# A change to a kernel

A Trainium2 kernel in raw Bass. Each change is traced through the code before it is run; then its result is given, and at the end why.

## The inputs

From the reference program:

~~~python
D_MODEL = 1024
BATCH = 1
SEQ = 512
DEPTH = 1
GRID_W = 64
CTX_LEN = 256
GLA_HEADS = 4
GLA_DK = 64
GLA_DV = 128
GLA_WIDTH = GLA_HEADS * GLA_DV
GATE_RANK = 16
GATE_NORMALIZER = 16.0
CHUNK = 64
POOL_WINDOWS = (2, 4, 8, 16)
POOL_GROUP = 128
POOL_WIDTH = POOL_GROUP * len(POOL_WINDOWS)
MIX_WIDTH = GLA_WIDTH + POOL_WIDTH
Q_COLS = GLA_HEADS * GLA_DK
K_COLS = GLA_HEADS * GLA_DK
V_COLS = GLA_WIDTH
G_COLS = GLA_WIDTH
A_COLS = 2 * GATE_RANK
P_COLS = POOL_WIDTH
OFF_K = Q_COLS
OFF_V = OFF_K + K_COLS
OFF_G = OFF_V + V_COLS
OFF_A = OFF_G + G_COLS
OFF_P = OFF_A + A_COLS
IN_COLS = OFF_P + P_COLS
N_GROUPS = 4
EXPERTS_PER_GROUP = 8
N_EXPERTS = N_GROUPS * EXPERTS_PER_GROUP
TOP_K_INNER = 2
D_EXPERT = 256
EPS = 1e-6
DEPTH_2 = 2
N_A_LAYERS = DEPTH_2 // 2
N_B_LAYERS = DEPTH_2 - N_A_LAYERS
GDN_HEADS = 8
GDN_DK = 128
GDN_DV = 128
GDN_KDIM = GDN_HEADS * GDN_DK
GDN_VDIM = GDN_HEADS * GDN_DV
QKV_DIM = 2 * GDN_KDIM + GDN_VDIM
CONV_WIDTH = 4
SB_HEADS = 8
def setup_inputs(seed=0):
    out = dict(first_inputs(seed))
    for name, value in second_inputs(seed + 1).items():
        if name != "x":
            out[name + "_2"] = value
    return out
def setup_inputs(seed=0):
    import zlib
    import numpy as np
    out = dict(_drawn_inputs(seed))
    spreads = {}
    factors = {'attn_norm_2': 5.377,
     'ffn_norm_2': 5.193,
     'gdn_o_gain_2': 8.0,
     'kv_norm_2': 23.134,
     'k_gain_2': 22.888,
     'sb_q_gain_2': 26.708}
    for name, (base, spread) in spreads.items():
        noise = np.random.default_rng([zlib.crc32(name.encode()), seed]).standard_normal(out[name].shape)
        drawn = base * np.exp(spread * noise) if base else spread * noise
        out[name] = __import__('jax').numpy.asarray(drawn.astype(out[name].dtype))
    for name, factor in factors.items():
        out[name] = (out[name] * factor).astype(out[name].dtype)
    return out
~~~

## The kernel

This version passes the check below. Parts that the changes do not touch are left out, as marked.

~~~python
from contextlib import ExitStack
import numpy as np
import concourse.bass as bass
from concourse import mybir
F32 = mybir.dt.float32
U8 = mybir.dt.uint8
F32R = mybir.dt.float32r
ALU = mybir.AluOpType
ACT = mybir.ActivationFunctionType
AX = mybir.AxisListType
P = 128
D = 1024
KT = D // P
T = 512
# ... lines 15 to 18 left out
SLOTS = 8
NEXP = 32
FF = 2816
FT = FF // P
HEADS = 8
# ... lines 24 to 26 left out
LEVELS = 6
# ... lines 28 to 37 left out
        self.at, n = {}, 0
# ... lines 39 to 88 left out
    blocks, at = [], {}
# ... lines 90 to 103 left out
def program(nc, xT, ctxT, stream, experts, small, params, heads8, wdec, table, windows, outT):
    with ExitStack() as ctx:
# ... lines 106 to 141 left out
        block_in = [kept_sem(f"block_in{s}") for s in range(SLOTS)]
# ... lines 143 to 199 left out
        def norm(name, src, dst, gain, shift=None, n=T, also=None, loads=None):
            with ExitStack() as st:
                sq = sb(name + "_sq", [P, KT, n], on=st)
                rs = sb(name + "_rs", [P, n], on=st)
                squared, summed, root, scaled = (sem(name + s) for s in ("_squared", "_summed", "_root", "_scaled"))
# ... lines 205 to 281 left out
        cs_zero, cs_ready, squared, summed, root, row_kept, mod_turned, mod_ready, gready = (
# ... lines 283 to 288 left out
        wd_zero, wd_in, wa_rounded, wa_split, w_rounded, w_split = (
# ... lines 290 to 296 left out
        with nc.Block() as block:
# ... lines 298 to 459 left out
            def _(act):
# ... lines 461 to 490 left out
                def keep(out, bank, scale=1.0, width=T, rows=slice(0, P)):
                    act.activation(out, ps[rows, bank, 0:width], ACT.Copy, scale=scale).then_inc(kept_act, 1)
# ... lines 493 to 683 left out
        with nc.Block() as block:
# ... lines 685 to 689 left out
            def _(pe):
# ... lines 691 to 731 left out
                def outputs(t):
                    bank = OUT_BANK[t]
                    pe.wait_ge(sc_kept, 2 * t + 2)
                    for n in range(2):
# ... lines 736 to 739 left out
                        for d in range(2):
                            for cc in range(2):
                                for h in (2 * n, 2 * n + 1):
# ... lines 743 to 745 left out
                                    pe.matmul(ps[:, bank + h % 2, o:o + 64],
                                              SS[r, 2 * d + h // 2, 4 + c if d == 0 else 11 - c, :],
                                              qb[r, 2 * d + h // 2, c * 64:(c + 1) * 64], start=False, stop=False,
                                              skip_group_check=True)
# ... lines 750 to 824 left out
            def _(act):
# ... lines 826 to 837 left out
                def root(n):
# ... lines 839 to 863 left out
            def _(ve):
# ... lines 865 to 884 left out
                def gate(t):
                    ve.wait_ge(o_sq, t + 1)
                    ve.scalar_tensor_tensor(oT[:, :, tile_of(t)], oT[:, :, tile_of(t)], col("gla"), gs[:, :, tile_of(t)],
                                            ALU.mult, ALU.mult).then_inc(o_gated, 1)
# ... lines 889 to 923 left out
        def fast_project_out(name, act_in, first_block, gate, next_block, meanwhile=None, places=None):
            with ExitStack() as st:
# ... lines 926 to 930 left out
                a_rounded, a_split, w_rounded, used, added = (
# ... lines 932 to 1020 left out
        one = sb("one", [P, 8, TT, 1], on=moe)
# ... lines 1022 to 1064 left out
        sg = sb("sg", [P, 2, 256], on=moe)
# ... lines 1066 to 1085 left out
        with nc.Block() as block:
# ... lines 1087 to 1167 left out
            def _(pe):
# ... lines 1169 to 1212 left out
                for b in range(TT):
                    m = pe.matmul(ps[:, 5, (b + 1) * NEXP:(TT + 1) * NEXP], ones,
                                  chosen[:, b:b + 1, :].to_broadcast([P, TT - b, NEXP]), start=False, stop=False,
                                  skip_group_check=True)
# ... lines 1217 to 1314 left out
            def _(act):
# ... lines 1316 to 1369 left out
                for x in (ab_hi, ab_lo):
                    act.activation(x[:, :, 8:32], tab[:, 0:KT * 24].rearrange("p (k n) -> p k n", k=KT), ACT.Copy,
                                   scale=0.0).then_inc(ab_rounded, 1)
# ... lines 1373 to 1434 left out
            def _(ve):
# ... lines 1436 to 1513 left out
                key, place, base, less, over_, more, upto_, beyond_by = (ex_[:, n, :] for n in range(8))
# ... lines 1515 to 1628 left out
        Z = sb("Z", [P, HEADS, T], on=gdn)
# ... lines 1630 to 1640 left out
        rs = sb("g_rs", [P, 2, 2, T], on=st)
# ... lines 1642 to 1644 left out
        relay, h_rounded, h_split, w_rounded, w_split = (
            sem(n) for n in ("g_relay", "g_h_rounded", "g_h_split", "g_w_rounded", "g_w_split"))
        merged, x_ready, squared_x, mean_sum, rooted_x, inverted_x, inv_out, fin_kept, scaled_x = (
# ... lines 1648 to 1651 left out
        def part(x, t, h):
# ... lines 1653 to 1657 left out
        with nc.Block() as block:
# ... lines 1659 to 1787 left out
            def _(act):
# ... lines 1789 to 1806 left out
                def round_x(t):
                    act.wait_ge(scaled_x, 8 * t + 8)
                    act.activation(inv_fin[:, t * P:(t + 1) * P], ps[:, 6 + t % 2, P:2 * P], ACT.Copy
                                   ).then_inc(fin_kept, 1)
                    for h in range(2):
                        act.activation(part(g_hi, t, h), part(hn, t, h), ACT.Copy).then_inc(h_rounded, 1)
# ... lines 1813 to 1874 left out
            def _(ve):
# ... lines 1876 to 1936 left out
                def one_turn(t, before, final):
                    def convolve(u, j):
                        ve.wait_ge(blocks_done, t * 8 + BG + place_of(u, j) + 1)
                        x, raw = head((Q, K, V)[j], t, u), ps[:, 4 * u + j, :]
                        for w in range(3, -1, -1):
                            tap = par[:, bass.ds((t * 2 + u) * 4 + PARAMS.at["conv"][0] + 32 * j + w, 1)]
                            late = 3 - w
# ... lines 1944 to 1996 left out
        with nc.Block() as block:
# ... lines 1998 to 2015 left out
            def _(pe):
# ... lines 2017 to 2054 left out
                def level(p, lv):
                    last = lv == LEVELS
# ... lines 2057 to 2067 left out
                    for u in range(2):
                        tT = tT2[:, p % 2, u, :]
                        pe.wait_ge(S["m_copy"][u], COPIES * p + (COPIES if last else 2 * lv))
# ... lines 2071 to 2102 left out
            def _(act):
                def exp_rows(p, u):
# ... lines 2105 to 2108 left out
                    act.activation(er[:, u, :], dm[:, u, :], ACT.Exp).then_inc(S["exprow"][u], 1)
                def exps(p, u):
                    act.wait_ge(S["diff"][u], 2 * p + 2)
                    act.activation(dm[:, u, :], dm[:, u, :], ACT.Exp).then_inc(S["expd"][u], 1)
# ... lines 2113 to 2132 left out
                def keep_result(p, u):
                    h = 2 * p + u
                    act.wait_ge(S["fin_done"][u], p + 1)
                    for n, keep in enumerate((V, K)):
                        act.activation(keep[:, h, :], ps[:, 4 * u + 2 + n, :], ACT.Copy).then_inc(S["fin_kept"][u], 1)
# ... lines 2138 to 2140 left out
                act.activation(flat(last_rs), flat(last_rs), ACT.Ln).then_inc(last_logs, 1)
                act.wait_ge(last_logs, 1)
                act.activation(flat(last_rs), flat(last_rs), ACT.Exp, scale=-0.5).then_inc(last_inverse, 1)
# ... lines 2144 to 2187 left out
            def _(ve):
# ... lines 2189 to 2247 left out
                for part in (difference, decays, read_products, first_level):
                    for u in range(2):
                        part(0, u)
# ... lines 2251 to 2298 left out
        eps_set, n_sum, n_root, n_inv, a_done, w_rounded, used, added = (
            sem(f"on_{n}") for n in ("eps_set", "sum", "root", "inv", "a_done", "w_rounded", "used", "added"))
        n_back, z_scaled, x_ready, x_rounded, x_split = (
            [sem(f"on_{n}{g}") for g in range(2)] for n in ("back", "z_scaled", "x_ready", "x_rounded", "x_split"))
# ... lines 2303 to 2308 left out
        t_places = (over("t_hhi", [P, KT, T], F32R, "St"), over("t_hlo", [P, KT, T], F32R, "Z"),
                    over("t_act", [P, FT, T], F32, "mix"), over("t_sq", [P, KT, T], F32, "hn"),
# ... lines 2311 to 2319 left out
        HT = T // 2
        x_first = (over("s_xhi", [P, 4, 4, HT], F32R, "St"), over("s_xlo", [P, 4, 4, HT], F32R, "Z"))
        x_more = over("s_xmore", [P, 4, 4, HT], F32R, "tab",
                      -(-(home["tab"] + 4 * TABLES["level"].start - 128) // 256) * 256 + 128 - home["tab"])
        x_last = over("s_xlast", [P, 2, 4, HT], F32R, "St", 18432)
        s_w = (over("s_wfirst", [P, 4, 2, 512], F32R, "hn"), over("s_wlast", [P, 3, 2, 512], F32R, "KD"))
        x_raw = (over("s_xraw", [P, 4, 4, HT], F32, "Z"), over("s_xlraw", [P, 2, 4, HT], F32, "St", 18432),
                 over("s_xmraw", [P, 4, 4, HT], F32, "tab",
                      -(-(home["tab"] + 4 * TABLES["level"].start - 128) // 256) * 256 + 128 - home["tab"]))
        s_raw = (over("s_wfraw", [P, 4, 2, 512], F32, "hn"), over("s_wlraw", [P, 3, 2, 512], F32, "KD"))
        d_w = over("d_w", [P, 2, 2, 1024], F32R, "hn")
        s_v = over("s_v", [P, 3, HT], F32, "mix", 4 * FT * T)
        def feed_forward(layer, came_used, came):
            act_, rs, a_hi, a_lo = (t_places[n] for n in (2, 4, 5, 6))
            sg = hctx[:, :, :].rearrange("p (a b) t -> p a (b t)", b=2)
# ... lines 2335 to 2353 stand in the diff
                return s_w[0][:, o, rest, :] if o < 4 else s_w[1][:, o - 4, rest, :]
            def x_hi(o):
                return x_first[0][:, o, :, :] if o < 4 else x_more[:, o - 4, :, :]
            def x_lo(o):
                return x_first[1][:, o, :, :] if o < 4 else x_last[:, o - 4, :, :] if o < 6 else x_more[:, 3, :, :]
            def x_of(o):
                return x_raw[0][:, o, :, :] if o < 4 else x_raw[1][:, o - 4, :, :] if o < 6 else x_raw[2][:, 3, :, :]
            def raw_w(o):
                return s_raw[0][:, o, 1, :] if o < 4 else s_raw[1][:, o - 4, 1, :]
            def out_of(p, o):
                return ps[:, 4 - 4 * (p % 2) + BANKS[o], 0:HT]
            def block(n, which, i):
                b = B0 + 2 * n + which
                return b % SLOTS, at(16 * (b // SLOTS + 1), i, 4)
            def weights(n, which, half):
                return ring[:, (B0 + 2 * n + which) % SLOTS, half * 512:(half + 1) * 512]
            def tensor(pe):
# ... lines 2371 to 2407 stand in the diff
                    pe.wait_ge(a_split, f + 1)
                    for n in PLACES:
                        if f == 0:
                            pe.wait_ge(act_ready, 4 + (FT - 1 if n >= 4 else FT))
                        c = slice(n * P, (n + 1) * P)
                        m = three(pe, ps[:, n, :], d_w[:, f % 2, 0, c], d_w[:, f % 2, 1, c],
                                  a_hi[:, f % 2, :], a_lo[:, f % 2, :], f == 0, f == FT - 1)
                        if f == FT - 1:
                            m.then_inc(last_row, 1)
                    if f < FT - 1:
                        m.then_inc(row_done, 1)
            def round_down(act, f):
# ... lines 2420 to 2426 stand in the diff
            def rest_of_down(ve, f):
                ve.wait_ge(w_rounded, 7 * FT + f + 1)
                ve.tensor_tensor(d_w[:, f % 2, 1, :], ring[:, (B1 + f) % SLOTS, :], d_w[:, f % 2, 0, :].bitcast(F32),
                                 ALU.subtract).then_inc(blocks_done, 1)
            def round_row(act, f):
# ... lines 2432 to 2438 stand in the diff
                ve.wait_ge(act_ready, 4 + f + 1)
                ve.tensor_tensor(act_[:, f, :], act_[:, f, :], rs[:, :], ALU.mult).then_inc(u_scaled, 1)
            def rest_of_row(ve, f):
                ve.wait_ge(a_rounded, f + 1)
# ... lines 2443 to 2449 stand in the diff
                act.activation(raw_of(k), res[:, k, :].rearrange("p (h t) -> p h t", h=2), ACT.Copy, scale=gain
                               ).then_inc(x_ready, 1)
                if k < 4:
                    act.activation(x_hi(0)[:, k, :], res[:, k, 0:HT], ACT.Copy, scale=gain).then_inc(x_rounded, 1)
            def square_tile(act, k):
# ... lines 2455 to 2524 stand in the diff
                    if f + 1 < FT and f + 1 >= 2:
                        round_down(act, f + 1)
            def gpsimd(pool):
                pool.wait_ge(squared, 1)
                for k in range(1, KT):
                    pool.wait_ge(squared, k + 1)
                    if k > 1:
                        pool.wait_ge(added_up, k - 1)
                    pool.tensor_tensor(sg[:, 0, :], sg[:, 0, :], sg[:, 1 + (k - 1) % 3, :], ALU.add
                                       ).then_inc(added_up, 1)
            def form_x(ve, out, one, two, part):
                ve.tensor_tensor(x_of(out)[:, part, :], x_of(one)[:, part, :], x_of(two)[:, part, :], ALU.subtract).then_inc(x_formed, 1)
            def rest_of_x(ve, o, rounded, part=slice(0, 4)):
                ve.wait_ge(x_rounded, rounded)
# ... lines 2539 to 2569 stand in the diff
                    m.then_inc(blocks_done, 2)
# ... lines 2571 to 2684 stand in the diff
                        rest_of_row(ve, f)
                        if f + 1 < FT:
                            scale_row(ve, f + 1)
                    if f + 1 < FT and f + 1 >= 2:
                        rest_of_down(ve, f + 1)
                for n, place in enumerate(PLACES):
                    ve.wait_ge(last_row, n + 1)
                    ve.tensor_tensor(res[:, place, :], ps[:, place, :], res[:, place, :], ALU.add
                                     ).then_inc(added, 1)
                    if beside is not None and n:
# ... lines 2695 to 2697 left out
        def last_heads(row_done, last_row, came):
            (copied, squared, summed, mean_read, rooted, inverted, normed, v_kept, h_rounded, h_split, w_rounded,
             used) = (sem(f"sb_{n}") for n in ("copied", "squared", "summed", "mean_read", "rooted", "inverted",
                                               "normed", "v_kept", "h_rounded", "h_split", "w_rounded", "used"))
# ... lines 2702 to 2719 left out
            def tensor(pe):
# ... lines 2721 to 2726 left out
                for n in range(TILES):
# ... lines 2728 to 2735 left out
                    x_hi, x_lo = (h_hi, h_lo) if n < HEADS else (kv_hi, kv_lo)
                    for i, k in enumerate(PLACES if n == 0 else range(KT)):
# ... lines 2738 to 2740 left out
                        m = three(pe, bank(n), w_hi[:, n % 2, c], w_lo[:, n % 2, c],
                                  x_hi[:, k, :], x_lo[:, k, :], i == 0, i == KT - 1)
# ... lines 2743 to 2756 left out
            def gpsimd(pool):
                pool.wait_ge(blocks_done, B2)
                for n in range(2):
                    pool.wait_ge(w_rounded, n + 1)
# ... lines 2761 to 2768 left out
            def round_block(act, n):
                s = (B2 + n) % SLOTS
                act.wait_ge(block_in[s], 16 * ((B2 + n) // SLOTS + 1))
                if n == 0:
                    act.wait_ge(row_done, FT - 1)
                if n == 1:
                    act.wait_ge(last_row, KT)
                act.activation(w_hi[:, n % 2, :], ring[:, s, :], ACT.Copy).then_inc(w_rounded, 1)
            def round_tile(act, n):
                k = PLACES[n]
                act.wait_ge(came, n + 1)
                act.activation(h_hi[:, k, :], res[:, k, :], ACT.Copy, scale=col("attn", KT + k)).then_inc(h_rounded, 1)
            def scalar(act):
# ... lines 2782 to 2785 left out
                def root(n):
                    act.wait_ge(mean_read, n + 1)
                    act.activation(roots[n % 8], roots[n % 8], ACT.Sqrt).then_inc(rooted, 1)
# ... lines 2789 to 2794 left out
                for n in range(BLOCKS):
# ... lines 2796 to 2808 left out
                    if n == 5:
                        act.wait_ge(x_column, 2)
                        act.activation(x_inv[:, :, 0], x_inv[:, :, 0], ACT.Sqrt).then_inc(x_rooted, 1)
# ... lines 2812 to 2814 left out
                for n in range(0, 8, 2):
                    act.activation(mix[:, n, :], ps[:, n, :], ACT.Copy, scale=x_inv[:, n // 2, :]).then_inc(v_kept, 1)
# ... lines 2817 to 2821 left out
            def vector(ve):
# ... lines 2823 to 2839 left out
                def rest_of_block(n):
                    ve.wait_ge(w_rounded, n + 1)
                    ve.tensor_tensor(w_lo[:, n % 2, :], ring[:, (B2 + n) % SLOTS, :], w_hi[:, n % 2, :].bitcast(F32),
                                     ALU.subtract).then_inc(blocks_done, 1)
                def normalise(n):
                    dst, gain = (Q, col("qgain")) if n < HEADS else (K, col("kgain"))
                    ve.wait_ge(rooted, n + 1)
                    ve.reciprocal(roots[n % 8], roots[n % 8]).then_inc(inverted, 1)
# ... lines 2848 to 2852 left out
                for n in range(BLOCKS):
# ... lines 2854 to 2860 left out
                    if n == 6:
                        ve.wait_ge(x_rooted, 1)
                        ve.reciprocal(x_inv[:, :, 0], x_inv[:, :, 0]).then_inc(x_rooted, 1)
# ... lines 2864 to 2880 left out
        with nc.Block() as block:
# ... lines 2882 to 2885 left out
            def _(pe):
# ... lines 2887 to 2935 left out
                for n in range(KT):
                    pe.wait_ge(blocks_done, BGO + n + 1)
                    for k in range(KT):
                        c = slice(k * P, (k + 1) * P)
                        if n == 0:
                            pe.wait_ge(x_split[k // 4], TT)
# ... lines 2942 to 2947 left out
            def _(ve):
# ... lines 2949 to 2963 left out
                def invert(n):
                    rows = slice(32 * n, 32 * n + 8)
                    ve.wait_ge(n_root, n + 1)
                    ve.reciprocal(nrm[rows, :], nrm[rows, :]).then_inc(n_inv, 1)
                def scale_z(n, g):
                    ve.wait_ge(n_back[g], n + 1)
                    if n:
                        ve.wait_ge(x_ready[g], n)
                    ve.scalar_tensor_tensor(tz[:, hs(g), :], Z[:, hs(g), chunk(n)], col("ogain"),
                                            four_heads(ps[:, 6 + g, :]), ALU.mult, ALU.mult).then_inc(z_scaled[g], 1)
                def rest_of_block(n):
                    ve.wait_ge(w_rounded, n + 1)
# ... lines 2976 to 2991 left out
                last = TT - 1
                rest_of_block(0)
                invert(last)
                for g in range(2):
                    scale_z(last, g)
                    ve.wait_ge(z_scaled[g], last + 1)
                    ve.wait_ge(o_kept2[g], last + 1)
                    ve.tensor_tensor(Q[:, hs(g), chunk(last)], Q[:, hs(g), chunk(last)], tz[:, hs(g), :], ALU.mult
                                     ).then_inc(x_ready[g], 1)
                for g in range(2):
                    ve.wait_ge(x_rounded[g], last + 1)
                    ve.tensor_tensor(a_lo[:, hs(g), chunk(last)], Q[:, hs(g), chunk(last)],
                                     a_hi[:, hs(g), chunk(last)].bitcast(F32), ALU.subtract).then_inc(x_split[g], 1)
# ... lines 3005 to 3014 left out
            def _(pool):
                for n in range(TT - 1):
                    for g in range(2):
# ... lines 3018 to 3020 left out
                        pool.tensor_tensor(x, x, tz[:, hs(g), :], ALU.mult).then_inc(x_ready[g], 1)
# ... lines 3022 to 3028 left out
            def _(act):
# ... lines 3030 to 3035 left out
                def round_x(n):
                    for g in range(2):
                        act.wait_ge(x_ready[g], n + 1)
                        act.activation(a_hi[:, hs(g), chunk(n)], Q[:, hs(g), chunk(n)], ACT.Copy
                                       ).then_inc(x_rounded[g], 1)
# ... lines 3041 to 3083 left out
        with nc.Block() as block:
            @block.tensor
            def _(pe):
                def scores(h):
# ... lines 3088 to 3090 left out
                    for a in range(TT):
                        own = slice(a * P, (a + 1) * P)
                        pe.matmul(z[:, own], K[:, h, own], Q[:, h, own], start=a == 0, stop=False,
                                  skip_group_check=True)
                        if a < TT - 1:
                            at, wide = SIDE[a]
                            pe.matmul(z[:, at:at + wide], K[:, h, own], Q[:, h, T - wide:T], start=a < 2, stop=False,
                                      skip_group_check=True)
# ... lines 3099 to 3120 left out
                def values(h):
# ... lines 3122 to 3125 left out
                    for a in range(TT):
                        own = slice(a * P, (a + 1) * P)
                        m = pe.matmul(out[:, own], V[:, a, h, :], att[:, h % 2, own], start=a == 0, stop=False,
                                      skip_group_check=True)
# ... lines 3130 to 3143 left out
            def _(act):
# ... lines 3145 to 3155 left out
                def weights(h):
                    act.wait_ge(rest_done, h + 1)
                    if h >= 2:
                        act.wait_ge(o_done, h - 1)
                    act.activation(att[:, h % 2, :], packed_ps(h), ACT.Exp).then_inc(att_done, 1)
                def keep(h):
                    act.wait_ge(o_done, h + 1)
                    act.activation(Q[:, h, :], ps[:, 6 + h % 2, :], ACT.Copy).then_inc(o_kept, 1)
# ... lines 3164 to 3194 left out
        a_rounded, a_split, w_rounded, used, added, stored = (
# ... lines 3196 to 3309 left out
~~~

## The check

Each version is built for the chip and then run in the instruction-level simulator with its race detector on. The run must end, and the outputs must be finite and agree with the reference within bounds. A version can fail by a data race, a semaphore race, a deadlock, NaN or inf, wrong values, a read of memory that it has not written, or a refusal by the build. The simulator fills memory that was never written with NaN and refuses most reads of bytes that still belong to an earlier tile. The race detector takes semaphore waits and drains, with what follows from them, as order. Queue order serves between TensorE's matmuls and transposes, except in the row-tile case below; on another engine it does not order a compute instruction's write after an earlier compute instruction's read, whatever the distance. It also counts as data races, when nothing orders them, two engines on one PSUM bank and 32-partition quadrant, reads included; two matmuls from different row tiles of one tiling mode into one bank and quadrant; and two Pool instructions in which different Q7 cores both read or both write the same 16 partitions, the cores being counted from each operand's start partition. A wait on an engine's compute instruction covers its earlier compute instructions. Most reads of SBUF or PSUM bytes last written under another tensor's name are refused, padding included.

## Change 1, to the kernel above

~~~diff
--- before.py
+++ after.py
@@ -2335,19 +2335,22 @@
             B0 = STREAM[f"gu{layer}"].start
             B1 = STREAM[f"down{layer}"].start
             names = ("x_ready", "x_formed", "x_rounded", "x_split", "squared", "added_up", "summed", "root",
-                     "formed", "w_rounded", "w_split", "product", "p_copied", "v_made", "u_made", "g_made",
+                     "formed", "w_rounded", "w_split", "product", "moved", "kept", "u_made",
                      "g_scaled", "silu", "u_scaled", "act_ready", "a_rounded", "a_split", "row_done", "last_row",
                      "added")
             (x_ready, x_formed, x_rounded, x_split, squared, added_up, summed, root,
-             formed, w_rounded, w_split, product, p_copied, v_made, u_made, g_made,
+             formed, w_rounded, w_split, product, moved, kept, u_made,
              g_scaled, silu_done, u_scaled, act_ready, a_rounded, a_split, row_done, last_row,
              added) = (sem(f"ff_{n}{layer}") for n in names)
             TURN = 4
             turns = (FT - 2) // TURN
-            A11, A21S, S2, S3, A12, S4, A22 = range(7)
-            BANKS = (0, 1, 2, 3, 0, 1, 3)
-            X_SPLIT = (1, 4, 5, 6, 7, 8, 9)
-            p1, q_sum, w_sum = (s_v[:, n, :] for n in range(3))
+            A11, S2, S3, S1, A12, S4, A22 = range(7)
+            B11, T2, T3, T1, B21, B22, T4 = range(7)
+            BANKS = (0, 1, 3, 2, 0, 2, 3)
+            ROUNDED = (1, 4, 2, 3, 5, 6, 7)
+            def done(p, o):
+                return max(7 * p, 1) if o == 0 else 7 * p + 7 + (p < FT - 1) if o == 6 else 7 * p + 1 + o
+            X_SPLIT = (1, 4, 6, 7, 8, 9, 10)
             def at(count, i, each):
                 return count if i is None else i * (TURN * each) + count
             def w_of(o, rest):
@@ -2371,37 +2374,42 @@
                 def times(p, o, i=None):
                     if o == 0:
                         pe.wait_ge(act_ready, at(p + 3, i, 1))
-                    if o in (0, 1):
-                        pe.wait_ge(w_split, at(6 * p + o + 1, i, 6))
-                    if o == 2:
+                        pe.wait_ge(w_split, at(6 * p + 1, i, 6))
+                    if o == 1:
                         pe.wait_ge(w_split, at(6 * p + 5, i, 6))
-                    if o == 4:
-                        pe.wait_ge(p_copied, at(p + 1, i, 1))
+                        pe.wait_ge(moved, at(2 * p + 1, i, 2))
+                    if o == 3:
+                        pe.wait_ge(moved, at(2 * p + 2, i, 2))
                     if o == 5:
                         pe.wait_ge(w_split, at(6 * p + 6, i, 6))
-                        pe.wait_ge(v_made, at(2 * p + 2, i, 2))
+                        pe.wait_ge(u_made, at(2 * p + 1, i, 2))
                     if o == 6:
                         pe.wait_ge(blocks_done, at(B0 + 2 * p + 2, i, 2))
-                        pe.wait_ge(u_made, at(2 * p + 1, i, 2))
                     for k in range(4):
                         c = slice(k * P, (k + 1) * P)
                         for last, w, x in ((0, 0, x_hi(o)), (0, 1, x_hi(o)), (1, 0, x_lo(o))):
-                            m = pe.matmul(out_of(p, o), w_of(o, w)[:, c], x[:, k, :], start=k == 0 and o < 4 and w < 1
-                                          and not last, stop=k == 3 and last == 1, skip_group_check=o >= 4)
+                            m = pe.matmul(out_of(p, o), w_of(o, w)[:, c], x[:, k, :], start=k == 0 and o in (0, 2) and w < 1
+                                          and not last, stop=k == 3 and last == 1, skip_group_check=o not in (0, 2))
                     m.then_inc(product, 1)
-                for o in range(7):
+                def one_pair(p, i=None):
+                    for o in range(1, 6):
+                        times(p, o, i)
+                    times(p + 1, 0, i)
+                    times(p, 6, i)
+                for o in range(6):
                     pe.wait_ge(x_split, X_SPLIT[o])
                     times(0, o)
-                    if o == 1:
+                    if o == 4:
                         pe.wait_ge(added_up, KT - 1)
                         pe.matmul(ps[:, 3, :], ones, sg[:, 0, :], start=True, stop=True).then_inc(summed, 1)
+                times(1, 0)
+                pe.wait_ge(x_split, X_SPLIT[6])
+                times(0, 6)
+                pe.wait_ge(root, 1)
                 with pe.Fori(0, turns) as i:
                     for q in range(TURN):
-                        if q == 0:
-                            pe.wait_ge(root, 1)
-                        for o in range(7):
-                            times(1 + q, o, i)
-                for o in range(7):
+                        one_pair(1 + q, i)
+                for o in range(1, 7):
                     times(FT - 1, o)
                 for f in range(FT):
                     pe.wait_ge(blocks_done, B1 + f + 1)
@@ -2420,7 +2428,7 @@
                 b = B1 + f
                 act.wait_ge(block_in[b % SLOTS], 16 * (b // SLOTS + 1))
                 if f < 2:
-                    act.wait_ge(product, 7 * (FT - 1) + 2 * f + 2)
+                    act.wait_ge(product, done(FT - 1, 1 if f == 0 else 3))
                 else:
                     act.wait_ge(row_done, f - 1)
                 act.activation(d_w[:, f % 2, 0, :], ring[:, b % SLOTS, :], ACT.Copy).then_inc(w_rounded, 1)
@@ -2432,7 +2440,7 @@
                 if f >= 2:
                     act.wait_ge(row_done, f - 1)
                 else:
-                    act.wait_ge(product, 7 * (FT - 1) + S4 + 1)
+                    act.wait_ge(product, done(FT - 1, S4))
                 act.wait_ge(u_scaled, f + 1)
                 act.activation(a_hi[:, f % 2, :], act_[:, f, :], ACT.Copy).then_inc(a_rounded, 1)
             def scale_row(ve, f):
@@ -2443,7 +2451,7 @@
                 ve.tensor_tensor(a_lo[:, f % 2, :], act_[:, f, :], a_hi[:, f % 2, :].bitcast(F32),
                                  ALU.subtract).then_inc(a_split, 1)
             def raw_of(k):
-                return x_raw[0][:, 0:4:3, k, :] if k < 4 else x_raw[1][:, 0:2, k - 4, :]
+                return x_raw[0][:, 0:3:2, k, :] if k < 4 else x_raw[1][:, 0:2, k - 4, :]
             def scale_tile(act, k):
                 act.wait_ge(came, k + 1)
                 gain = col("ffn", 8 * layer + k)
@@ -2455,70 +2463,94 @@
                 if k >= 4:
                     act.wait_ge(added_up, k - 3)
                 act.activation(sg[:, k and 1 + (k - 1) % 3, :], res[:, k, :], ACT.Square).then_inc(squared, 1)
+            def round_x(act, o, formed_, part=slice(0, 4)):
+                act.wait_ge(x_formed, formed_)
+                act.activation(x_hi(o)[:, part, :], x_of(o)[:, part, :], ACT.Copy).then_inc(x_rounded, 1)
             def scalar_beside(act, n):
                 scale_tile(act, n)
                 square_tile(act, n)
+                if n == 3:
+                    for o in (A11, S3, S1, S2):
+                        round_w(act, 0, o)
+                if n == 4:
+                    round_x(act, T1, 1)
+                if n == 5:
+                    round_x(act, T2, 2, slice(0, 2))
+                    round_x(act, T3, 4, slice(0, 2))
             def round_w(act, n, o, i=None):
                 if o == A11:
                     act.wait_ge(block_in[block(n, 0, i)[0]], block(n, 0, i)[1])
-                if o in (A21S, S2, S3, S4):
-                    act.wait_ge(formed, at(4 * n + (A21S, S2, S3, S4).index(o) + 1, i, 4))
+                if o in (S3, S1, S2, S4):
+                    act.wait_ge(formed, at(4 * n + (S3, S1, S2, S4).index(o) + 1, i, 4))
                 if o in (A11, A12, A22) and n:
-                    act.wait_ge(product, at(7 * (n - 1) + o + 1, i, 7))
+                    act.wait_ge(product, at(done(n - 1, o), i, 7))
                 src = {A11: weights(n, 0, 0), A12: weights(n, 0, 1), A22: weights(n, 1, 1)}.get(o)
-                act.activation(w_of(o, 0), raw_w(o) if src is None else src, ACT.Copy
-                               ).then_inc(w_rounded, 1)
-            def copy_first(act, p, i=None):
-                act.wait_ge(product, at(7 * p + 1, i, 7))
-                act.activation(p1, out_of(p, 0), ACT.Copy).then_inc(p_copied, 1)
+                act.activation(w_of(o, 0), raw_w(o) if src is None else src, ACT.Copy).then_inc(w_rounded, 1)
+            def start_second(act, p, i=None):
+                act.wait_ge(product, at(done(p, 0), i, 7))
+                act.activation(out_of(p, 1), out_of(p, 0), ACT.Copy).then_inc(moved, 1)
+            def start_third(act, p, i=None):
+                act.wait_ge(product, at(done(p, 1), i, 7))
+                act.activation(out_of(p, 3), out_of(p, 1), ACT.Copy).then_inc(moved, 1)
+            def keep(act, p, o, i=None):
+                to = s_v[:, p % 2, :] if o == 1 else s_v[:, 2, :]
+                act.wait_ge(product, at(done(p, o), i, 7))
+                act.activation(to, out_of(p, o), ACT.Copy).then_inc(kept, 1)
             def gate(act, p, i=None):
                 act.wait_ge(g_scaled, at(2 * p + 2, i, 2))
                 act.activation(sg[:, p % 4, :], sg[:, p % 4, :], ACT.Silu).then_inc(silu_done, 1)
             def scalar(act):
-                def round_x(o, formed_, part=slice(0, 4)):
-                    act.wait_ge(x_formed, formed_)
-                    act.activation(x_hi(o)[:, part, :], x_of(o)[:, part, :], ACT.Copy
-                                   ).then_inc(x_rounded, 1)
-                def one_pair(p, i=None):
-                    copy_first(act, p, i)
-                    for o in range(5):
+                def one_pair(p, i=None, late=False):
+                    start_third(act, p, i)
+                    keep(act, p, 1, i)
+                    round_w(act, p + 1, A11, i)
+                    keep(act, p, 2, i)
+                    for o in (S3, S1, S2, A12):
                         round_w(act, p + 1, o, i)
-                    gate(act, p, i)
-                    for o in range(5, 7):
-                        round_w(act, p + 1, o, i)
-                for o in range(4):
-                    round_w(act, 0, o)
-                round_x(1, 1)
+                    if not late:
+                        gate(act, p, i)
+                    round_w(act, p + 1, S4, i)
+                    start_second(act, p + 1, i)
+                    round_w(act, p + 1, A22, i)
+                    if late:
+                        gate(act, p, i)
                 scalar_beside(act, KT - 2)
-                round_x(2, 2, slice(0, 3))
+                round_x(act, T2, 5, slice(2, 3))
                 scale_tile(act, KT - 1)
-                round_x(2, 5, slice(3, 4))
+                start_second(act, 0)
+                round_x(act, T2, 7, slice(3, 4))
+                square_tile(act, KT - 1)
+                round_x(act, T3, 9, slice(2, 4))
                 act.wait_ge(came_used, KT)
-                round_w(act, 0, 4)
-                square_tile(act, KT - 1)
-                round_x(3, 7)
-                copy_first(act, 0)
-                round_w(act, 0, 5)
-                round_x(4, 7)
-                round_w(act, 0, 6)
-                round_x(5, 7)
+                round_w(act, 0, A12)
+                round_x(act, B21, 9)
+                round_w(act, 0, S4)
+                start_third(act, 0)
+                keep(act, 0, 1)
+                round_x(act, B22, 9)
+                keep(act, 0, 2)
+                round_w(act, 0, A22)
+                round_x(act, T4, 9)
                 act.wait_ge(root, 1)
-                act.activation(rs[:, :], rs[:, :], ACT.Sqrt).then_inc(root, 1)
-                round_x(6, 7)
-                for o in range(5):
+                act.activation(rs[:, :], rs[:, :], ACT.Ln).then_inc(root, 1)
+                act.wait_ge(root, 2)
+                act.activation(rs[:, :], rs[:, :], ACT.Exp, scale=-0.5).then_inc(root, 1)
+                for o in (A11, S3, S1, S2, A12, S4):
                     round_w(act, 1, o)
+                start_second(act, 1)
+                round_w(act, 1, A22)
                 gate(act, 0)
-                for o in range(5, 7):
-                    round_w(act, 1, o)
                 with act.Fori(0, turns) as i:
                     for q in range(TURN):
                         one_pair(1 + q, i)
-                copy_first(act, FT - 1)
+                start_third(act, FT - 1)
+                keep(act, FT - 1, 1)
+                keep(act, FT - 1, 2)
                 for f in range(2):
                     round_down(act, f)
+                gate(act, FT - 1)
                 for f in range(2):
                     round_row(act, f)
-                gate(act, FT - 1)
                 for f in range(1, FT):
                     if f >= 2:
                         round_row(act, f)
@@ -2539,31 +2571,24 @@
                 ve.tensor_tensor(x_lo(o)[:, part, :], x_of(o)[:, part, :],
                                  x_hi(o)[:, part, :].bitcast(F32), ALU.subtract).then_inc(x_split, 1)
             def form(ve, n, o, i=None):
-                place = raw_w(o)
-                if o == A21S:
+                if n:
+                    ve.wait_ge(product, at(done(n - 1, o), i, 7))
+                if o == S3:
                     s, v = block(n, 1, i)
                     ve.wait_ge(block_in[s], v)
-                    if n:
-                        ve.wait_ge(product, at(7 * (n - 1) + A21S + 1, i, 7))
+                    one, two, op = weights(n, 0, 0), weights(n, 1, 0), ALU.subtract
+                if o == S1:
                     one, two, op = weights(n, 1, 0), weights(n, 1, 1), ALU.add
                 if o == S2:
-                    ve.wait_ge(formed, at(4 * n + 1, i, 4))
-                    if n:
-                        ve.wait_ge(product, at(7 * (n - 1) + S2 + 1, i, 7))
-                    one, two, op = raw_w(A21S), weights(n, 0, 0), ALU.subtract
-                if o == S3:
-                    if n:
-                        ve.wait_ge(product, at(7 * (n - 1) + S3 + 1, i, 7))
-                    one, two, op = weights(n, 0, 0), weights(n, 1, 0), ALU.subtract
+                    ve.wait_ge(formed, at(4 * n + 2, i, 4))
+                    one, two, op = raw_w(S1), weights(n, 0, 0), ALU.subtract
                 if o == S4:
-                    ve.wait_ge(formed, at(4 * n + 2, i, 4))
-                    if n:
-                        ve.wait_ge(product, at(7 * (n - 1) + S4 + 1, i, 7))
+                    ve.wait_ge(formed, at(4 * n + 3, i, 4))
                     one, two, op = weights(n, 0, 1), raw_w(S2), ALU.subtract
-                ve.tensor_tensor(place, one, two, op).then_inc(formed, 1)
+                ve.tensor_tensor(raw_w(o), one, two, op).then_inc(formed, 1)
             def rest_of_w(ve, n, o, i=None):
                 src = {A11: weights(n, 0, 0), A12: weights(n, 0, 1), A22: weights(n, 1, 1)}.get(o)
-                ve.wait_ge(w_rounded, at(7 * n + o + 1, i, 7))
+                ve.wait_ge(w_rounded, at(7 * n + ROUNDED[o], i, 7))
                 m = ve.tensor_tensor(w_of(o, 1), raw_w(o) if src is None else src,
                                      w_of(o, 0).bitcast(F32), ALU.subtract)
                 if o == A22:
@@ -2571,114 +2596,130 @@
                 else:
                     m.then_inc(w_split, 1)
             def vector_beside(ve, n):
+                if n == 3:
+                    s, v = block(0, 0, None)
+                    ve.wait_ge(block_in[s], v)
+                    for o in (S3, S1, S2):
+                        form(ve, 0, o)
+                    for o in (A11, S3, S1):
+                        rest_of_w(ve, 0, o)
                 if n == 4:
                     ve.wait_ge(x_ready, 4)
-                    form_x(ve, 1, 3, 0, slice(0, 4))
-                    rest_of_x(ve, 0, 4)
-                if n == KT - 3:
-                    s, v = block(0, 0, None)
-                    ve.wait_ge(block_in[s], v)
-                    for o in (A21S, S2, S3):
-                        form(ve, 0, o)
-                    for o in (A11, A21S, S3):
-                        rest_of_w(ve, 0, o)
-                if n == KT - 2:
-                    ve.wait_ge(x_ready, KT - 1)
+                    form_x(ve, T1, T3, B11, slice(0, 4))
+                    rest_of_x(ve, B11, 4)
+                if n == 5:
+                    part = slice(0, 2)
+                    ve.wait_ge(x_ready, 6)
                     ve.wait_ge(x_formed, 1)
-                    form_x(ve, 2, 5, 1, slice(0, 3))
-                    form_x(ve, 3, 5, 3, slice(0, 3))
+                    form_x(ve, T2, B22, T1, part)
                     ve.wait_ge(x_formed, 2)
-                    form_x(ve, 6, 4, 2, slice(0, 3))
-                    rest_of_x(ve, 1, 5, slice(0, 3))
-                    rest_of_x(ve, 2, 6, slice(0, 3))
+                    form_x(ve, T4, B21, T2, part)
+                    form_x(ve, T3, B22, T3, part)
+                    rest_of_x(ve, T2, 6, part)
+                if n == 6:
+                    part = slice(2, 3)
+                    ve.wait_ge(x_ready, 7)
+                    form_x(ve, T2, B22, T1, part)
+                    ve.wait_ge(x_formed, 5)
+                    form_x(ve, T4, B21, T2, part)
+                    rest_of_x(ve, T2, 8, part)
             def vector(ve, beside=None):
                 def row_of(p, i, a, b):
                     return act_[:, p, a:b] if i is None else flat(act_[:, bass.ds(i * TURN + p, 1), a:b])
-                def first_sums(p, i=None):
-                    ve.wait_ge(p_copied, at(p + 1, i, 1))
-                    ve.wait_ge(product, at(7 * p + 3, i, 7))
-                    ve.tensor_tensor(q_sum, p1, out_of(p, 2), ALU.add).then_inc(v_made, 1)
-                    ve.wait_ge(v_made, at(2 * p + 1, i, 2))
-                    ve.tensor_tensor(w_sum, q_sum, out_of(p, 1), ALU.add).then_inc(v_made, 1)
                 def up_late(p, i=None):
-                    ve.wait_ge(v_made, at(2 * p + 2, i, 2))
-                    ve.wait_ge(product, at(7 * p + 4, i, 7))
-                    ve.tensor_tensor(row_of(p, i, HT, T), w_sum, out_of(p, 3), ALU.add).then_inc(u_made, 1)
+                    ve.wait_ge(product, at(done(p, 3), i, 7))
+                    ve.wait_ge(kept, at(2 * p + 2, i, 2))
+                    ve.tensor_tensor(row_of(p, i, HT, T), s_v[:, 2, :], out_of(p, 3), ALU.add).then_inc(u_made, 1)
                 def gate_early(p, i=None):
-                    ve.wait_ge(product, at(7 * p + 5, i, 7))
+                    ve.wait_ge(product, at(done(p, 4), i, 7))
                     ve.tensor_tensor(sg[:, p % 4, 0:HT], out_of(p, 0), rs[:, 0:HT], ALU.mult).then_inc(g_scaled, 1)
                 def gate_late(p, i=None):
-                    ve.wait_ge(product, at(7 * p + 6, i, 7))
-                    ve.tensor_tensor(sg[:, p % 4, HT:T], q_sum, out_of(p, 1), ALU.add).then_inc(g_made, 1)
-                    ve.wait_ge(g_made, at(p + 1, i, 1))
-                    ve.tensor_tensor(sg[:, p % 4, HT:T], sg[:, p % 4, HT:T], rs[:, HT:T], ALU.mult
-                                     ).then_inc(g_scaled, 1)
+                    ve.wait_ge(product, at(done(p, 5), i, 7))
+                    ve.tensor_tensor(sg[:, p % 4, HT:T], out_of(p, 5), rs[:, HT:T], ALU.mult).then_inc(g_scaled, 1)
                 def up_early(p, i=None):
-                    ve.wait_ge(product, at(7 * p + 7, i, 7))
-                    ve.tensor_tensor(row_of(p, i, 0, HT), q_sum, out_of(p, 3), ALU.add).then_inc(u_made, 1)
+                    ve.wait_ge(product, at(done(p, 6), i, 7))
+                    ve.tensor_tensor(row_of(p, i, 0, HT), s_v[:, p % 2, :], out_of(p, 6), ALU.add).then_inc(u_made, 1)
                 def gated(p, i=None):
                     ve.wait_ge(u_made, at(2 * p + 2, i, 2))
                     ve.wait_ge(silu_done, at(p + 1, i, 1))
                     ve.tensor_tensor(row_of(p, i, 0, T), row_of(p, i, 0, T), sg[:, p % 4, :], ALU.mult
                                      ).then_inc(act_ready, 1)
-                def one_pair(p, i=None):
+                def one_pair(p, i=None, late=False):
                     rest_of_w(ve, p + 1, A11, i)
-                    form(ve, p + 1, A21S, i)
-                    first_sums(p, i)
-                    form(ve, p + 1, S2, i)
-                    rest_of_w(ve, p + 1, A21S, i)
-                    up_late(p, i)
                     form(ve, p + 1, S3, i)
                     rest_of_w(ve, p + 1, S3, i)
-                    gate_early(p, i)
+                    up_late(p, i)
+                    form(ve, p + 1, S1, i)
+                    form(ve, p + 1, S2, i)
+                    rest_of_w(ve, p + 1, S1, i)
+                    if not late:
+                        gate_early(p, i)
                     rest_of_w(ve, p + 1, A12, i)
-                    gate_late(p, i)
+                    if not late:
+                        gate_late(p, i)
                     form(ve, p + 1, S4, i)
                     rest_of_w(ve, p + 1, S2, i)
                     rest_of_w(ve, p + 1, S4, i)
                     up_early(p, i)
                     rest_of_w(ve, p + 1, A22, i)
+                    if late:
+                        ve.wait_ge(root, 3)
+                        gate_early(p, i)
+                        gate_late(p, i)
                     gated(p, i)
                 ve.sem_inc(act_ready, 4)
-                last = slice(3, 4)
+                last, half = slice(3, 4), slice(2, 4)
+                form(ve, 0, S4)
+                rest_of_w(ve, 0, A12)
+                rest_of_w(ve, 0, S2)
                 ve.wait_ge(x_ready, KT)
-                form_x(ve, 2, 5, 1, last)
-                ve.wait_ge(x_formed, 5)
-                form_x(ve, 6, 4, 2, last)
-                rest_of_x(ve, 1, 5, last)
-                rest_of_x(ve, 2, 7, last)
-                form_x(ve, 3, 5, 3, last)
-                rest_of_w(ve, 0, A12)
-                form(ve, 0, S4)
-                rest_of_w(ve, 0, S2)
-                rest_of_x(ve, 3, 8)
+                form_x(ve, T2, B22, T1, last)
+                ve.wait_ge(x_formed, 7)
+                form_x(ve, T4, B21, T2, last)
+                rest_of_x(ve, T2, 9, last)
+                form_x(ve, T3, B22, T3, half)
+                rest_of_x(ve, T3, 7, slice(0, 2))
+                rest_of_x(ve, T3, 10, half)
+                rest_of_x(ve, T1, 5)
+                rest_of_x(ve, B21, 11)
                 rest_of_w(ve, 0, S4)
-                rest_of_x(ve, 4, 9)
+                rest_of_x(ve, B22, 12)
+                up_late(0)
+                rest_of_w(ve, 0, A22)
+                rest_of_x(ve, T4, 13)
                 ve.wait_ge(summed, 1)
                 ve.tensor_scalar(rs[:, :], ps[:, 3, :], 1.0 / D, EPS, ALU.mult, ALU.add).then_inc(root, 1)
-                rest_of_w(ve, 0, A22)
-                rest_of_x(ve, 5, 10)
-                rest_of_x(ve, 6, 11)
-                ve.wait_ge(root, 2)
-                ve.reciprocal(rs[:, :], rs[:, :]).then_inc(root, 1)
+                rest_of_w(ve, 1, A11)
+                form(ve, 1, S3)
+                rest_of_w(ve, 1, S3)
+                form(ve, 1, S1)
+                form(ve, 1, S2)
+                rest_of_w(ve, 1, S1)
+                rest_of_w(ve, 1, A12)
+                form(ve, 1, S4)
+                rest_of_w(ve, 1, S2)
+                rest_of_w(ve, 1, S4)
+                up_early(0)
+                rest_of_w(ve, 1, A22)
                 ve.wait_ge(root, 3)
-                one_pair(0)
+                gate_early(0)
+                gate_late(0)
+                gated(0)
                 with ve.Fori(0, turns) as i:
                     for q in range(TURN):
                         one_pair(1 + q, i)
                 p = FT - 1
                 for f in range(2):
                     scale_row(ve, f)
-                first_sums(p)
                 up_late(p)
                 for f in range(2):
                     rest_of_down(ve, f)
                 gate_early(p)
                 gate_late(p)
+                up_early(p)
+                gated(p)
                 for f in range(2):
                     rest_of_row(ve, f)
-                up_early(p)
-                gated(p)
                 scale_row(ve, 2)
                 for f in range(1, FT):
                     if f >= 2:
~~~

### Trace

1. Hunks in order.
- Constants: semaphores `moved`, `kept` replace `p_copied`, `v_made`, `g_made`. Products are renumbered A11,S2,S3,S1,A12,S4,A22, with new `BANKS`, `ROUNDED`, `done` and `X_SPLIT`.
- `tensor`: new waits; `start` only for o in (0,2); times(p+1,0) is issued before times(p,6).
- `round_down`, `round_row`: product counts now go through `done`.
- `raw_of`: the late half of tiles 0-3 moves to place 2.
- ACT: `round_x` is hoisted; `scalar_beside` gains work at n=3,4,5; `start_second`, `start_third` and `keep` copy banks; root becomes Ln and Exp; `scalar` is reordered.
- DVE: `form`, `rest_of_w` and `vector_beside` are reordered; the sums are shortened; the `vector` prologue is rewritten.

2. Do the `done` counts match PE order? PE issues (0,0)..(0,5) as products 1-6, (1,0) as 7, (0,6) as 8.
- Pair 1 gives 9-13 for o=1..5, then (2,0)=14 and (1,6)=15. `done(1,1)`=7+1+1=9, `done(2,0)`=14, `done(1,6)`=7+7+1=15, `done(0,6)`=8.
- Five turns of four cover p=1..20 and end at 148. Then p=21 gives 149..154; `done(21,1)`=149, and `done(21,6)`=147+7+0=154.
- In the loop the count steps 28 per turn, matching 7*TURN.

The counts hold.

3. Algebra.
- Bank 0 holds A11·B11, is copied to bank 1, and S2·T2 is added there: U2. U2 is copied to bank 2, and S1·T1 is added: U4.
- Bank 3 holds S3·T3, kept in s_v[2]; `up_late` = P7+U4, which is C22.
- Bank 0 + A12·B21 is C11. Bank 2 + S4·B22 is C12.
- Bank 3 + A22·(B21−T2), plus kept U2, is C21.
- `raw_of(k<4)` puts the early half in place 0 (B11) and the late half in place 2 (T3's place, holding B12). T1 = place 2 − place 0, and T3 = B22 − place 2. Right.

4. Are the seeded banks legal? ACT writes fp32 to PSUM, and the matmuls into banks 1, 2 (5, 6) have no start flag. The Trainium skill's PSUM page says such a matmul accumulates only where the written-bit is set, and ACT does not set it. So the bits must come from the preceding phase's matmuls. In this function the down rows write `ps[:, n, :]` over all columns of each bank, but the earlier out-projection that precedes it is left out. The printed lines neither refute nor prove it.

5. PSUM and s_v hazards in steady state.
- o=1 waits `moved` 2p+1, so bank 0 has been read before o=4 writes it. o=3 waits `moved` 2p+2.
- o=5 waits `u_made` 2p+1, so bank 2 has been read by `up_late`, which itself waited `kept` 2p+2. That also frees bank 3 for o=6.
- `moved` alternates second, third: start_second(0), start_third(0), start_second(1), start_third(1).
- (p,0) waits act_ready p+3, that is gated(p−2), which covers reuse of the banks and of s_v[p%2].

These are closed by the waits quoted.

6. x counters.
- `x_formed`: T1=1; n=5 gives T2,T4,T3 = 2,3,4; n=6 gives T2,T4 = 5,6; in `vector`, T2 last=7, T4 last=8, T3 half=9.
- `x_rounded`: four for B11, T1=5, T2=6, T3=7, T2=8, T2=9, T3=10, B21=11, B22=12, T4=13. The `rest_of_x` arguments agree.
- `x_split`: B11 1, T2 2-4, T3 5-6, T1 7, B21 8, B22 9, T4 10, equal to `X_SPLIT`.

The numbers are consistent; whether the order of issue can reach them is the next question.

7. w counters for n=0.
- ACT in `scalar_beside(3)` runs `for o in (A11, S3, S1, S2)`, so `w_rounded` reaches 4.
- DVE in `vector_beside(3)` forms S3, S1, S2 and then runs rest_of_w for A11, S3, S1, needing w_rounded 1, 2, 3. It finishes.
- n=5: ACT's two roundings need x_formed 2 and 4, both issued before DVE's `rest_of_x(ve, T2, 6, part)`. It finishes.
- n=6: DVE needs x_rounded 8. ACT issues it at `round_x(act, T2, 5, slice(2, 3))`, right after `scalar_beside(act, KT - 2)`, needing only x_formed 5. It finishes, leaving x_formed at 6 and w_rounded at 4.

8. Can the two prologues proceed together from that state?

DVE in `vector`:
- `ve.sem_inc(act_ready, 4)`.
- `form(ve, 0, S4)` waits formed 3, which holds (S3, S1, S2).
- `rest_of_w(ve, 0, A12)` waits `w_rounded` ≥ 7*0 + ROUNDED[4] = 5.
- Only after it come `rest_of_w(ve, 0, S2)` and `form_x(ve, T2, B22, T1, last)`, the seventh increment of x_formed.

ACT in `scalar`:
- `scale_tile(act, KT - 1)` needs came 8, which DVE's residual adds give before `vector`.
- `start_second(act, 0)` waits product 1. PE has act_ready 4 ≥ 3, w_split 1 (A11) and x_split 1, so it comes.
- `round_x(act, T2, 7, slice(3, 4))` waits `x_formed` ≥ 7. x_formed is 6.
- The fifth `w_rounded`, `round_w(act, 0, A12)`, stands after this, after `round_x(act, T3, 9, ...)` and after the came_used wait.

So DVE waits for w_rounded 5, which ACT gives only past x_formed 7. ACT waits for x_formed 7, which DVE gives only past w_rounded 5.

9. Can another increment break the cycle? `w_rounded` is incremented in `round_w` and `round_down`, both on ACT and both later in its program. `x_formed` is incremented only in `form_x` on DVE. `gpsimd` touches only `squared` and `added_up`. Each engine's program is sequential, so a blocked wait holds all that follows. The removed prologue had the last-tile `form_x` calls ahead of `rest_of_w(ve, 0, A12)`; the new one puts that call first. The cycle stands on every schedule.

10. Remaining places, briefly.
- `form(ve, 0, S4)` writes the KD place without a `came_used` wait of its own; DVE's own adds wait on the finished rows, but the earlier phase's use of KD is left out.
- The earlier writes to hn, St and tab at n=3..5 also rest on left-out lines.
- The Ln and Exp on `rs` are separated by `root` 2, and the readers wait `root` 3.

None of these is met with certainty before step 8.

11. Weighing: the written-bit and buffer-timing doubts are possible only. The circular wait between ACT's `round_x(act, T2, 7, ...)` and DVE's `rest_of_w(ve, 0, A12)` is certain in the first feed-forward layer. The forecast is that the run will stop there with ACT, DVE and PE waiting for ever.

Verdict before the run: it deadlocks (chance of passing: 3 in 100).

### Result

The version deadlocked.

~~~text
DeadlockException: Deadlock detected!
simulate(): machine quiescent with 29 timeline(s) still parked — deadlock:
  core 0 I-11076: parked on SemWait { wait: SyncWait { sync_type: semaphore, id: 167, ant_name: Some("ff_w_rounded0"), wait_mode: sem_ge_imm, wait_value: Some(5), wait_reg: None }, receive_overhead_ns: 7 }
  core 0 I-11866: parked on SemWait { wait: SyncWait { sync_type: semaphore, id: 162, ant_name: Some("ff_squared0"), wait_mode: sem_ge_imm, wait_value: Some(8), wait_reg: None }, receive_overhead_ns: 8 }
  core 0 I-12024: parked on SemWait { wait: SyncWait { sync_type: semaphore, id: 159, ant_name: Some("ff_x_formed0"), wait_mode: sem_ge_imm, wait_value: Some(7), wait_reg: None }, receive_overhead_ns: 8 }
[cut]
~~~

## Trying a fix

Step 8 found this cycle: `ff_w_rounded0` at 5 is DVE's `rest_of_w(ve, 0, A12)`, `ff_x_formed0` at 7 is ACT's `round_x(act, T2, 7, slice(3, 4))`. `ff_squared0` at 8 is Pool, behind ACT's last `square_tile`. The weight trio must follow the last `form_x`, `form` after `came_used`.

~~~diff
--- before.py
+++ after.py
@@ -2670,7 +2670,4 @@
                 ve.sem_inc(act_ready, 4)
                 last, half = slice(3, 4), slice(2, 4)
-                form(ve, 0, S4)
-                rest_of_w(ve, 0, A12)
-                rest_of_w(ve, 0, S2)
                 ve.wait_ge(x_ready, KT)
                 form_x(ve, T2, B22, T1, last)
@@ -2681,4 +2678,7 @@
                 rest_of_x(ve, T3, 7, slice(0, 2))
                 rest_of_x(ve, T3, 10, half)
+                rest_of_w(ve, 0, A12)
+                form(ve, 0, S4)
+                rest_of_w(ve, 0, S2)
                 rest_of_x(ve, T1, 5)
                 rest_of_x(ve, B21, 11)
~~~

DVE now reaches `x_formed` 9 before it asks for `w_rounded` 5, so ACT passes both waits and rounds A12. `form(ve, 0, S4)` gives `formed` 4 before DVE asks for `w_rounded` 6, and S2's raw sum is still read before its remainder replaces it. The totals stay. The risks are older uses of `hn`, `St` and `tab` at the earlier tiles, and written-bits of the seeded banks, which rest on left-out lines. Chance of passing: 66 in 100.

The patched version passed the check.

The run confirms that the cycle of step 8 is gone and that the new counts fit; the patched version was not run on a chip. It cures the fault. "The weight trio must follow the last `form_x`" is too strong: only `rest_of_w(ve, 0, A12)` must, while `form(ve, 0, S4)` and `rest_of_w(ve, 0, S2)` wait just for `formed` 3 and `w_rounded` 4, the form staying ahead of the remainder that replaces S2's raw sum. Moving the form behind `came_used` guesses at left-out lines, and it gives up that early work.

## Why change 1 failed

The rule comes from the code: each engine runs its program in order, and both semaphores have no other source. A wait can therefore only be met by an increment that stands before the other engine's blocked wait.

Before the change the removed prologue kept to this. The vector engine issued its last-tile T2 form before it asked for A12's rounding, and the scalar engine waited for no later form before it rounded A12. A chip would hang too (not run).

The trace in hindsight. The forecast was right, and step 8 decided it. Step 9 rightly excluded other sources. Steps 2, 6 and 7 hold on a recount.

Steps 4 and 10 rested on left-out lines: the written-bits under the seeded banks, and early writes to the hn, KD, St and tab places. The deadlock does not settle those doubts. The patched version still seeds banks by ACT copies and makes the same early writes to hn, St and tab, so in the simulator its bits held and those writes met no race; that settles nothing about the chip. Its `form(ve, 0, S4)` now stands behind a rounding that follows `came_used`, so the patched version's run did not test the early write to KD.

To carry over. When a prologue on two engines is reordered, write each engine's counts at the hand-over and walk both lists together: check that the increment which a blocked wait still needs does not stand behind a wait that needs, directly or through a further engine, an increment from behind the first.
